# A change to a kernel

A Trainium2 kernel in Tile. Each change is traced through the code before it is run; then its result is given, and at the end why.

## The inputs

From the reference program:

~~~python
D_MODEL = 1024
BATCH = 1
SEQ = 256
DEPTH = 1
CHUNK = 64
Q_BLOCK = 128
MEM_LEN = 256
MEM_HEADS = 4
MEM_DIM = D_MODEL // MEM_HEADS
FOX_DIM = 64
FOX_W = D_MODEL // 4
FOX_HEADS = FOX_W // FOX_DIM
DIFF_QK_DIM = 32
DIFF_V_DIM = 2 * DIFF_QK_DIM
DIFF_W = D_MODEL // 4
DIFF_HEADS = DIFF_W // DIFF_V_DIM
HGRN_DIM = 128
HGRN_W = D_MODEL - FOX_W - DIFF_W
HGRN_HEADS = HGRN_W // HGRN_DIM
MIX_W = FOX_W + DIFF_W + HGRN_W
IN_SIZES = (FOX_W, FOX_W, FOX_W, FOX_HEADS, DIFF_W, DIFF_W, DIFF_W, HGRN_W, HGRN_W, HGRN_W, HGRN_W)
IN_W = sum(IN_SIZES)
N_EXPERTS = 16
N_GROUPS = 4
EXPERTS_PER_GROUP = N_EXPERTS // N_GROUPS
TOP_K = 2
EXPERT_FF = D_MODEL // 2
ALPHA = (2 * DEPTH) ** 0.25
BETA = (8 * DEPTH) ** -0.25
LN_EPS = 1e-5
kernel_name = 'hybrid_fox_diff_hgrn2_moe_encoder'
_drawn_inputs = setup_inputs
def setup_inputs(seed: int = 0) -> dict:
    key = jax.random.key(seed)
    ks = jax.random.split(key, 26)
    f32 = jnp.float32
    def nrm(k, shape, scale):
        return jax.random.normal(k, shape, f32) * scale
    d = D_MODEL
    return {
        'x': nrm(ks[0], (BATCH, SEQ, d), 1.0),
        'mem': nrm(ks[1], (BATCH, MEM_LEN, d), 1.0),
        'ln_in_g': 1.0 + nrm(ks[2], (d,), 0.02),
        'ln_in_b': nrm(ks[3], (d,), 0.02),
        'w_in': nrm(ks[4], (DEPTH, d, IN_W), d ** -0.5),
        'fox_fb': jax.random.uniform(ks[5], (DEPTH, FOX_HEADS), f32, 1.0, 3.0),
        'lam_q1': nrm(ks[6], (DEPTH, DIFF_QK_DIM), 0.1),
        'lam_k1': nrm(ks[7], (DEPTH, DIFF_QK_DIM), 0.1),
        'lam_q2': nrm(ks[8], (DEPTH, DIFF_QK_DIM), 0.1),
        'lam_k2': nrm(ks[9], (DEPTH, DIFF_QK_DIM), 0.1),
        'diff_norm_g': 1.0 + nrm(ks[10], (DEPTH, DIFF_V_DIM), 0.02),
        'hgrn_lb': nrm(ks[11], (DEPTH, HGRN_W), 0.1),
        'hgrn_norm_g': 1.0 + nrm(ks[12], (DEPTH, HGRN_DIM), 0.02),
        'w_out': nrm(ks[13], (DEPTH, MIX_W, d), BETA * MIX_W ** -0.5),
        'mem_wq': nrm(ks[14], (DEPTH, d, d), d ** -0.5),
        'mem_wk': nrm(ks[15], (DEPTH, d, d), d ** -0.5),
        'mem_wv': nrm(ks[16], (DEPTH, d, d), d ** -0.5),
        'mem_wo': nrm(ks[17], (DEPTH, d, d), BETA * d ** -0.5),
        'router_w': nrm(ks[18], (d, N_EXPERTS), d ** -0.5),
        'router_b': nrm(ks[19], (N_EXPERTS,), 0.01),
        'w1': nrm(ks[20], (DEPTH, N_EXPERTS, d, EXPERT_FF), d ** -0.5),
        'w3': nrm(ks[21], (DEPTH, N_EXPERTS, d, EXPERT_FF), d ** -0.5),
        'w2': nrm(ks[22], (DEPTH, N_EXPERTS, EXPERT_FF, d), BETA * EXPERT_FF ** -0.5),
        'ln_g': 1.0 + nrm(ks[23], (DEPTH, 3, d), 0.02),
        'ln_b': nrm(ks[24], (DEPTH, 3, d), 0.02),
    }
def setup_inputs(seed=0):
    import zlib
    import numpy as np
    out = dict(_drawn_inputs(seed))
    spreads = {}
    factors = {'lam_q1': 2.692,
     'lam_k1': 2.687,
     'lam_k2': 8.0,
     'diff_norm_g': 3.487,
     'hgrn_norm_g': 3.507}
    for name, (base, spread) in spreads.items():
        noise = np.random.default_rng([zlib.crc32(name.encode()), seed]).standard_normal(out[name].shape)
        drawn = base * np.exp(spread * noise) if base else spread * noise
        out[name] = jnp.asarray(drawn.astype(out[name].dtype))
    for name, factor in factors.items():
        out[name] = (out[name] * factor).astype(out[name].dtype)
    return out
~~~

## The kernel

This version passes the check below. Parts that the changes do not touch are left out, as marked.

~~~python
import math
from contextlib import ExitStack
import concourse.bass as bass
import concourse.tile as tile
from concourse import mybir
from concourse.masks import make_identity
from concourse._compat import with_exitstack
F32 = mybir.dt.float32
F32R = mybir.dt.float32r
BF = mybir.dt.bfloat16
I32 = mybir.dt.int32
AF = mybir.ActivationFunctionType
OP = mybir.AluOpType
AX = mybir.AxisListType
PSUM = bass.MemoryType.PSUM
P = 128
T = 256
D = 1024
KT = 8
# ... lines 20 to 22 left out
ALPHA = 2.0 ** 0.25
IALPHA = 1.0 / ALPHA
EPS = 1e-5
LAM_INIT = 0.2
NEG = -1e30
SLOT = 8 * 260
# ... lines 29 to 37 left out
):
    nc = tc.nc
    V, S, G, TE = nc.vector, nc.scalar, nc.gpsimd, nc.tensor
    def tap(name, ap):
        if dbg is not None and name in dbg:
            nc.sync.dma_start(dbg[name], ap)
    x, mem, w_in, w_out = x[0], mem[0], w_in[0], w_out[0]
    mem_wq, mem_wk, mem_wv, mem_wo = mem_wq[0], mem_wk[0], mem_wv[0], mem_wo[0]
    w1, w3, w2 = w1[0], w3[0], w2[0]
    out = out[0]
    const = ctx.enter_context(tc.tile_pool(name="const", bufs=1))
    small = ctx.enter_context(tc.tile_pool(name="small", bufs=4))
    keep = ctx.enter_context(tc.tile_pool(name="keep", bufs=1))
    ringa = ctx.enter_context(tc.tile_pool(name="ringa", bufs=1))
    p1 = ctx.enter_context(tc.tile_pool(name="p1", bufs=4, space=PSUM))
    p2 = ctx.enter_context(tc.tile_pool(name="p2", bufs=2, space=PSUM))
    xa_ctx = ExitStack()
# ... lines 55 to 61 stand in the diff
    def ring():
        pool, tag = slots[ring_pos[0] % len(slots)]
        ring_pos[0] += 1
        slot_n[0] += 1
        return pool.tile([P, SLOT], F32, tag=tag, name=f"w_{slot_n[0]}")
# ... lines 67 to 73 stand in the diff
    def ps1(name):
        cnt[0] += 1
        return p1.tile([P, 512], F32, tag="p1", name=f"{name}_{cnt[0]}")
    def ps2(name):
        cnt[0] += 1
        return p2.tile([P, 1024], F32, tag="p2", name=f"{name}_{cnt[0]}")
    xz = keep.tile([P, 2, D], F32, tag="xz", name="xz")
    for tb in range(2):
        nc.sync.dma_start(xz[:, tb, :], x[tb * P:(tb + 1) * P, :])
# ... lines 83 to 88 left out
    S.dma_start(vecs[65:66, 0:64], diff_norm_g)
    S.dma_start(vecs[65:66, 64:128], diff_norm_g)
    def load_w(src, c0, n):
        t = ring()
        nc.sync.dma_start(
            t[:, :KT * n].rearrange("p (k n) -> p k n", k=KT),
# ... lines 95 to 100 stand in the diff
    make_identity(nc, identb)
    epsc = const.tile([P, 2], F32, tag="epsc", name="epsc")
    G.memset(epsc[:, 0:1], EPS)
    G.memset(epsc[:, 1:2], EPS * IALPHA * IALPHA)
    rowU = mix.tile([P, 2, P], F32, tag="rowU", name="rowU")
    G.memset(rowU, 1.0)
    G.affine_select(out=rowU[:, 0, :], in_=rowU[:, 0, :], compare_op=OP.is_ge, fill=0.0,
                    base=0, pattern=[[1, P]], channel_multiplier=-1)
    rowG = mix.tile([P, 2, P], F32, tag="rowG", name="rowG")
    G.memset(rowG, 8.0)
    G.affine_select(out=rowG[:, 1, :], in_=rowG[:, 1, :], compare_op=OP.is_gt, fill=0.0,
# ... lines 112 to 115 left out
        G.affine_select(out=foxm[:, i, 1, :], in_=foxm[:, i, 1, :], compare_op=OP.is_ge,
                        fill=NEG, base=0, pattern=[[-1, P]], channel_multiplier=1)
    dfm = mix.tile([P, 3, P], BF, tag="dfm", name="dfm")
# ... lines 119 to 121 left out
    LEVELS = [128, 64, 32, 16, 8, 4, 2]
    lmask = {}
    for B in LEVELS:
# ... lines 125 to 128 left out
        G.affine_select(out=m, in_=m, compare_op=OP.is_ge, fill=0.0, base=0,
                        pattern=[[-B, P // B], [0, B]], channel_multiplier=1)
        G.affine_select(out=m, in_=m, compare_op=OP.is_ge, fill=0.0, base=h - 1,
                        pattern=[[B, P // B], [0, B]], channel_multiplier=-1)
        lmask[B] = m.rearrange("p a b -> p (a b)")
    ones_seg = mix.tile([P, 8, 64], BF, tag="ones_seg", name="ones_seg")
# ... lines 135 to 138 left out
    G.affine_select(out=strict[:, 0, :], in_=strict[:, 0, :], compare_op=OP.is_gt, fill=0.0,
                    base=0, pattern=[[1, P]], channel_multiplier=-1)
    iota1 = const.tile([P, CAP], F32, tag="iota1", name="iota1")
    G.iota(iota1, pattern=[[1, CAP]], base=1, channel_multiplier=0,
           allow_small_or_imprecise_dtypes=True)
    tiew = const.tile([P, 4], F32, tag="tiew", name="tiew")
    G.iota(tiew, pattern=[[-1, 4]], base=4, channel_multiplier=0,
           allow_small_or_imprecise_dtypes=True)
    iota16 = const.tile([P, NE], F32, tag="iota16", name="iota16")
    G.iota(iota16, pattern=[[1, NE]], base=0, channel_multiplier=0,
           allow_small_or_imprecise_dtypes=True)
# ... lines 150 to 154 left out
    fb = const.tile([P, 4], F32, tag="fb", name="fb")
    G.dma_start(fb, fox_fb.to_broadcast([P, 4]))
    lamv = const.tile([P, 4, 32], F32, tag="lamv", name="lamv")
# ... lines 158 to 163 left out
    dg8 = const.tile([P, 1], F32, tag="dg8", name="dg8")
# ... lines 165 to 169 left out
    def bcast_rows(ln, gb):
        for i in range(2):
            src = (ln_in_g, ln_in_b)[i].unsqueeze(0) if ln < 0 else (ln_g, ln_b)[i][0, ln:ln + 1, :]
            row = keep.tile([1, D], F32, tag="row", name=f"row{ln}_{i}")
            G.dma_start(row, src)
            G.partition_broadcast(gb[:, i, :], row)
        return gb
    def rsqrt(dst, v, eps_ap, eps, n):
        l = sm([P, n], "rs_l")
        S.activation(l, v, AF.Ln, bias=eps_ap)
        S.activation(dst, l, AF.Exp, scale=-0.5)
        a = sm([P, n], "rs_a")
        V.scalar_tensor_tensor(a, v, eps, dst, op0=OP.add, op1=OP.mult)
# ... lines 183 to 190 left out
        mv = sm([P, 2], "mv")
# ... lines 192 to 195 left out
    def do_split(full, a, k0, k1, c0, c1):
        hi, lo = a
        S.copy(hi[:, k0:k1, c0:c1], full)
        V.tensor_sub(lo[:, k0:k1, c0:c1], full, hi[:, k0:k1, c0:c1].bitcast(F32))
    def to_T(src, ln, a, tb, full=None, raw=False):
        ps = ps2("tr")
        for kt in range(KT):
            TE.transpose(ps[:, kt * P:(kt + 1) * P], src[:, kt * P:(kt + 1) * P], ident)
        c0, c1 = tb * P, (tb + 1) * P
        for half in range(2):
            k0, k1 = half * 4, half * 4 + 4
            if full is None:
                cnt[0] += 1
                f = xa.tile([P, 4, P], F32, tag="tf", name=f"tf_{cnt[0]}", bufs=2)
            else:
                f = full[:, k0:k1, c0:c1]
            if raw:
                i = ps[:, half * 512:(half + 1) * 512].rearrange("p (k t) -> p k t", k=4)
                if half == 0:
                    S.copy(f, i)
                else:
                    V.tensor_copy(f, i)
            else:
                for kt in range(k0, k1):
                    if half == 0:
                        S.activation(f[:, kt - k0, :], ps[:, kt * P:(kt + 1) * P], AF.Identity,
                                     scale=gcol(ln, kt), bias=bcol(ln, kt))
                    else:
                        V.tensor_scalar(f[:, kt - k0, :], ps[:, kt * P:(kt + 1) * P],
                                        gcol(ln, kt), bcol(ln, kt), op0=OP.mult, op1=OP.add)
            if a is not None:
                do_split(f, a, k0, k1, c0, c1)
    def split_w(wt):
        t, n = wt
        cnt[0] += 1
        wh = xa.tile([P, SLOT], F32R, tag="wh", name=f"wh_{cnt[0]}", bufs=2)
        wl = xa.tile([P, SLOT], F32R, tag="wl", name=f"wl_{cnt[0]}", bufs=2)
        for half in range(2):
            sl = slice(half * 4 * n, (half + 1) * 4 * n)
            S.copy(wh[:, sl], t[:, sl])
            V.tensor_sub(wl[:, sl], t[:, sl], wh[:, sl].bitcast(F32))
        return tuple(a[:, :KT * n].rearrange("p (k n) -> p k n", k=KT) for a in (wh, wl))
    def proj_a(o, w, cb, a):
        wh, wl = w
        ah, al = a
        c = slice(cb * P, (cb + 1) * P)
        for kt in range(KT):
            TE.matmul(o, wh[:, kt, c], ah[:, kt, :], start=(kt == 0), stop=False)
# ... lines 244 to 266 stand in the diff
        to_T(z, -1, hT, tb)
# ... lines 268 to 330 stand in the diff
    A01 = hA[:, 1024:1536].rearrange("p (n t) -> p n t", n=4)
    G.memset(hA[:, :1024], 0.0)
    def bc(ap, n):
        return ap.to_broadcast(list(ap.shape[:-1]) + [n])
    def apply_level(Sps, mask):
        V.copy_predicated(A, mask.bitcast(mybir.dt.int16).unsqueeze(1).to_broadcast([P, 8, P]),
                          Sps.rearrange("p (n t) -> p n t", n=8))
    def level_x(B):
        X = w6(f"X{B}")[:, :1024]
        cf = hc.rearrange("p a t -> p (a t)")
        hB = B // 2
        xv = X.rearrange("p (n b) -> p n b", b=B)
        cv = cf.rearrange("p (n b) -> p n b", b=B)
        kv = hk.rearrange("p a t -> p (a t)").rearrange("p (n b) -> p n b", b=B)
# ... lines 345 to 355 stand in the diff
            s01 = sm([P, 4, 1], "s01")
            V.tensor_add(s01, cv[:, :, 63:64], cv[:, :, 127:128])
            V.tensor_sub(xv[:, :, :64], bc(s01, 64), cv[:, :, :64])
            V.tensor_sub(xv[:, :, 64:128], bc(cv[:, :, 127:128], 64), cv[:, :, 64:128])
            V.tensor_copy(xv[:, :, 128:192], cv[:, :, 128:192])
            V.tensor_add(xv[:, :, 192:256], cv[:, :, 192:256], bc(cv[:, :, 191:192], 64))
            S.activation(X, X, AF.Exp)
# ... lines 363 to 388 stand in the diff
            if tb == 0:
                TE.matmul(po[:, c], A[:, 2 * n, :], hv[:, 0, c], start=True, stop=True)
            else:
                TE.matmul(po[:, c], A01[:, n, :], hv[:, 0, c], start=True, stop=False)
                TE.matmul(po[:, c], A[:, 2 * n + 1, :], hv[:, 1, c], start=False, stop=True)
        sq = w6("hsq")
        ss = sm([P, 4], "hss")
        pov = po.rearrange("p (n d) -> p n d", n=4)
        S.activation(sq[:, :512], po, AF.Square, scale=math.sqrt(1.0 / 128))
        V.reduce_sum(ss, sq[:, :512].rearrange("p (n d) -> p n d", n=4), axis=AX.X)
        rs = sm([P, 4], "hrs")
        rsqrt(rs, ss, epsc[:, 0:1], EPS, 4)
        yo = sq[:, 512:1024]
        V.tensor_mul(yo.rearrange("p (n d) -> p n d", n=4), pov, bc(rs.unsqueeze(2), P))
        V.tensor_mul(yo, yo, hgs[:, tb, :])
        pt = ps1("hyT")
        for n in range(4):
# ... lines 406 to 439 stand in the diff
        nm = sm([P, nh], name + "nm")
        V.tensor_scalar_mul(nm, mx, -scale)
        se = sm([P, nh], name + "se")
        for i in range(nh):
            S.activation(dst_view[:, i], ps_view[:, i], AF.Exp, scale=scale,
                         bias=nm[:, i:i + 1], accum_out=se[:, i:i + 1])
# ... lines 446 to 454 stand in the diff
        banks = [psl[:, par * 512:par * 512 + 2 * ns] for par in range(2)]
        for par in range(2):
            bv = banks[par]
            mrhs = foxm[:, :, 1, :] if tb == 0 else foxm.rearrange("p a b t -> p (a b t)")
            TE.matmul(bv if tb else bv.rearrange("p (a t) -> p a t", a=2), identb, mrhs,
                      start=True, stop=False)
        for pr in range(2):
            for par in range(2):
                rows = slice(64 * par, 64 * par + 64)
                TE.matmul(banks[par][:, pr * ns:(pr + 1) * ns], fq[rows, pr, tq], fk[rows, pr, :ns],
                          start=False, stop=False)
        for pr in range(2):
            for par in range(2):
                hd = 2 * pr + par
# ... lines 469 to 477 left out
        psv = psl.rearrange("p (a c) -> p a c", a=2)[:, :, :2 * ns].rearrange(
            "p a (b s) -> p a b s", b=2)
        mx = sm([P, 2, 2], "fmx")
        V.reduce_max(mx, psv, axis=AX.X)
# ... lines 482 to 485 left out
        for hh in range(4):
            S.activation(pv[:, hh, :], psv[:, hh // 2, hh % 2, :], AF.Exp, scale=0.125,
                         bias=nm[:, hh:hh + 1], accum_out=se[:, hh:hh + 1])
        r = sm([P, 4], "fr")
        V.reciprocal(r, se)
        for hh in range(4):
            V.tensor_scalar(pv[:, hh, :], pv[:, hh, :], r[:, hh:hh + 1], None, op0=OP.mult)
        for sb in range(tb + 1):
            pt = ps1("fpt")
            for hh in range(4):
                TE.transpose(pt[:, hh * P:(hh + 1) * P], pv[:, hh, sb * P:(sb + 1) * P], ident)
            ptv = pt.rearrange("p (h t) -> p h t", h=4)
            if sb == 0:
# ... lines 499 to 582 stand in the diff
        S.activation(rs, rs, AF.Exp, scale=-0.5)
        V.tensor_mul(a, ms, rs)
# ... lines 585 to 647 stand in the diff
        for hd in range(4):
            for kk in range(2):
                TE.matmul(psl[:, hd * 256:(hd + 1) * 256], qT[:, 2 * hd + kk, tq],
                          kT[:, 2 * hd + kk, :], start=(kk == 0), stop=(kk == 1))
        pv = Pm[:, 4 * tb:4 * tb + 4, :]
        r = softmax_rows(psl.rearrange("p (h s) -> p h s", h=4), pv, 4, 1.0 / 16, "m")
        for hd in range(4):
            V.tensor_scalar(pv[:, hd, :], pv[:, hd, :], r[:, hd:hd + 1], None, op0=OP.mult)
        for sb in range(2):
            pt = ps1("mpt")
            for hd in range(4):
# ... lines 659 to 663 left out
        for g in range(2):
            pa = ps1("ma")
            for dd in range(4):
                d = 4 * g + dd
                for sb in range(2):
                    TE.matmul(pa[:, dd * P:(dd + 1) * P], mv[:, sb, d * P:(d + 1) * P],
                              PmT[:, tb, sb, d // 2, :], start=(sb == 0), stop=(sb == 1))
            cnt[0] += 1
            f = xa.tile([P, 4, P], F32, tag="tf", name=f"tf_{cnt[0]}", bufs=2)
            if g == 0:
                S.copy(f, pa.rearrange("p (k t) -> p k t", k=4))
# ... lines 675 to 681 stand in the diff
    scores = sm([P, 2, NE], "scores")
    lg = ps1("lg")
    for tb in range(2):
        ln_norm(xz[:, tb, :], 1, EPSA)
        to_T(xz[:, tb, :], 1, None, tb, full=h2T)
        rp = ps1("rp")
        for g in range(4):
            for k2 in range(2):
                kt = 2 * g + k2
                TE.matmul(rp[32 * g:32 * g + 32, :P], rw[:, kt, :], h2T[:, kt, tb * P:(tb + 1) * P],
                          start=(k2 == 0), stop=(k2 == 1), tile_position=(0, 32 * g))
        rs = xa.tile([P, 4, P], F32, tag="tf", name=f"rs_{tb}", bufs=2)[:, 0, :]
# ... lines 694 to 696 left out
        V.reduce_sum(z, lg[:, tb * P:(tb + 1) * P].rearrange("p (g e) -> p e g", g=4)[:, :NE, :],
                     axis=AX.X)
        S.activation(z, z, AF.Exp, scale=-1.0)
# ... lines 700 to 717 left out
    V.tensor_tensor(t1, t1, t2, op=OP.max)
# ... lines 719 to 721 left out
    V.reduce_max(gm, gs, axis=AX.X)
    V.tensor_tensor(t1, gs, bc(gm.unsqueeze(2), 4), op=OP.is_ge)
    V.tensor_mul(t1, t1, tiew.unsqueeze(1).to_broadcast([P, 2, 4]))
    V.reduce_max(gm, t1, axis=AX.X)
    V.tensor_tensor(t2, t1, bc(gm.unsqueeze(2), 4), op=OP.is_equal)
# ... lines 727 to 730 left out
    V.tensor_tensor(mskg, bg, bc(t2.unsqueeze(3), 4), op=OP.mult)
    V.tensor_tensor(mskg, mskg, bc(ing.unsqueeze(3), 4), op=OP.add)
# ... lines 733 to 735 left out
    for tb in range(2):
# ... lines 737 to 747 left out
    V.reduce_sum(gsum, oh, axis=AX.X)
    V.reciprocal(gsum, gsum)
    V.tensor_tensor(gate, oh, bc(gsum.unsqueeze(2), NE), op=OP.mult)
# ... lines 751 to 753 left out
    pp = ps1("pos")
# ... lines 755 to 758 left out
    TE.matmul(pp[:, 2 * NE:3 * NE], strict[:, 1, :], selb[:, 1, :], start=False, stop=True)
    pos = const.tile([P, 2, NE], F32, tag="pos", name="pos")
    V.scalar_tensor_tensor(pos, pp[:, :2 * NE].rearrange("p (b e) -> p b e", b=2), 1.0, sel,
                           op0=OP.add, op1=OP.mult)
    cmax = sm([P, 1], "cmax")
# ... lines 764 to 769 stand in the diff
        ws = []
        for src in (w1, w3):
            for c in range(2):
                t = ring()
                tv = t[:, :2048].rearrange("p (k n) -> p k n", k=4)
                nc.sync.dma_start(tv, src[e, 512 * c:512 * c + 512, :].rearrange(
                    "(k p) n -> p k n", p=P))
                ws.append(tv)
# ... lines 778 to 783 left out
    def mt_tile(shape, name, bufs, dt=F32):
        cnt[0] += 1
        return moe.tile(shape, dt, tag=name, name=f"{name}_{cnt[0]}", bufs=bufs)
    for pr in range(NE // 2):
# ... lines 788 to 790 left out
        for tb in range(2):
# ... lines 792 to 797 left out
        for kt in range(KT):
# ... lines 799 to 802 left out
        for kt in range(KT):
            if kt < 4:
                S.activation(xgT[:, kt, :], xg[:, kt * P:(kt + 1) * P], AF.Identity,
                             scale=gcol(1, kt), bias=bcol(1, kt))
# ... lines 807 to 809 left out
        for ee in range(2):
# ... lines 811 to 842 left out
            for tb in range(2):
                cp = ps2("cp")
                for half in range(2):
                    rows = slice(64 * half, 64 * half + 64)
# ... lines 847 to 850 left out
    with tc.If(rv > CAP):
# ... lines 852 to 854 left out
        for tb in range(2):
# ... lines 856 to 862 left out
        V.tensor_scalar(go, pos, float(CAP), None, op0=OP.is_gt)
        V.tensor_mul(go, go, gate)
        V.tensor_scalar_mul(go, go, IALPHA)
        for e in range(NE):
            ws = load_expert(e)
            for tb in range(2):
# ... lines 869 to 878 left out
                tp = ps1("ohT")
                for c in range(4):
                    TE.transpose(tp[:, c * P:(c + 1) * P], hid[:, c * P:(c + 1) * P], ident)
                hT4 = mt_tile([P, 512], "ysb", 2)
                V.tensor_copy(hT4, tp)
                yp = ps2("oy")
                for half in range(2):
                    for kt in range(4):
                        TE.matmul(yp[:, half * 512:half * 512 + 512], hT4[:, kt * P:(kt + 1) * P],
                                  ws[4 + kt // 2][:, kt % 2, half * 512:half * 512 + 512],
# ... lines 889 to 894 stand in the diff
        ln_norm(z, 1, EPSA)
        V.tensor_mul(z, z, gb[:, 0, :])
        V.tensor_add(z, z, gb[:, 1, :])
        nc.sync.dma_start(out[tb * P:(tb + 1) * P, :], z)
_INS = ['x', 'mem', 'ln_in_g', 'ln_in_b', 'w_in', 'fox_fb', 'lam_q1', 'lam_k1', 'lam_q2', 'lam_k2',
        'diff_norm_g', 'hgrn_norm_g', 'w_out', 'mem_wq', 'mem_wk', 'mem_wv', 'mem_wo',
        'router_w', 'router_b', 'w1', 'w3', 'w2', 'ln_g', 'ln_b']
_OUTS = [((1, 256, 1024), 'float32')]
def kernel(**inputs):
# ... lines 904 to 910 left out
    for name in _INS:
        a = _np.ascontiguousarray(inputs[name])
        arrays[f"in_{name}_dram"] = a
        args.append(nc.dram_tensor(f"in_{name}_dram", a.shape, _mybir.dt.from_np(a.dtype), kind="ExternalInput").ap())
    for i, (shape, dtype) in enumerate(_OUTS):
        dt = _mybir.dt.from_np(_np.dtype(dtype))
        args.append(nc.dram_tensor(f"out_{i}_dram", shape, dt, kind="ExternalOutput").ap())
# ... lines 918 to 922 left out
~~~

## The check

Each version is built for the chip and then run in the instruction-level simulator with its race detector on. The run must end, and the outputs must be finite and agree with the reference within bounds. A version can fail by a data race, a semaphore race, a deadlock, NaN or inf, wrong values, a read of memory that it has not written, or a refusal by the build. The simulator fills memory that was never written with NaN and refuses most reads of bytes that still belong to an earlier tile. Tile gives a tile its slot at its first write; tiles of one tag take their slots in the order in which the code first writes them, while other ready work may be reordered; a deadlock over slots is found when the kernel is built. The race detector takes semaphore waits and drains, with what follows from them, as order. Queue order serves between TensorE's matmuls and transposes, except in the row-tile case below; on another engine it does not order a compute instruction's write after an earlier compute instruction's read, whatever the distance. It also counts as data races, when nothing orders them, two engines on one PSUM bank and 32-partition quadrant, reads included; two matmuls from different row tiles of one tiling mode into one bank and quadrant; and two Pool instructions in which different Q7 cores both read or both write the same 16 partitions, the cores being counted from each operand's start partition. A wait on an engine's compute instruction covers its earlier compute instructions. Most reads of SBUF or PSUM bytes last written under another tensor's name are refused, padding included.

## Change 1, to the kernel above

~~~diff
--- before.py
+++ after.py
@@ -55,7 +55,7 @@
     xa = xa_ctx.enter_context(tc.tile_pool(name="xa", bufs=1))
     mix_ctx = ExitStack()
     mix = mix_ctx.enter_context(tc.tile_pool(name="mix", bufs=1, side="right"))
-    NA = 4
+    NA = 3
     slots = [(ringa, f"wa{i}") for i in range(NA)]
     ring_pos = [0]
     slot_n = [0]
@@ -67,7 +67,7 @@
     cnt = [0]
     def t8(dt=F32):
         cnt[0] += 1
-        return xa.tile([P, KT, T], dt, tag="t8", name=f"t8_{cnt[0]}", bufs=6)
+        return xa.tile([P, KT, T], dt, tag="t8", name=f"t8_{cnt[0]}", bufs=7)
     def sm(shape, name, dt=F32):
         cnt[0] += 1
         return small.tile(shape, dt, tag=f"sm_{'_'.join(map(str, shape))}_{dt}", name=f"{name}_{cnt[0]}")
@@ -95,6 +95,7 @@
             src[:, c0:c0 + n].rearrange("(k p) n -> p k n", p=P),
         )
         return t, n
+    S.preload_act_table_set("natural_log_exp_and_others")
     ident = const.tile([P, P], F32, tag="ident", name="ident")
     make_identity(nc, ident)
     identb = const.tile([P, P], BF, tag="identb", name="identb")
@@ -244,23 +245,185 @@
             TE.matmul(o, wh[:, kt, c], al[:, kt, :], start=False, stop=False)
         for kt in range(KT):
             TE.matmul(o, wl[:, kt, c], ah[:, kt, :], start=False, stop=(kt == KT - 1))
-    def proj_b(o, w, tb, a):
+    def proj_b(o, w, tb, a, order=range(KT)):
         wh, wl = w
         ah, al = a
         c = slice(tb * P, (tb + 1) * P)
-        for kt in range(KT):
-            TE.matmul(o, ah[:, kt, c], wh[:, kt, :], start=(kt == 0), stop=False)
+        order = list(order)
+        for kt in order:
+            TE.matmul(o, ah[:, kt, c], wh[:, kt, :], start=(kt == order[0]), stop=False)
             TE.matmul(o, al[:, kt, c], wh[:, kt, :], start=False, stop=False)
-        for kt in range(KT):
-            TE.matmul(o, ah[:, kt, c], wl[:, kt, :], start=False, stop=(kt == KT - 1))
+        for kt in order:
+            TE.matmul(o, ah[:, kt, c], wl[:, kt, :], start=False, stop=(kt == order[-1]))
+    LOGEXP, SILU = "natural_log_exp_and_others", "silu_and_others"
+    def preload(name):
+        tc.keep_in_program_order(S.preload_act_table_set(name))
     def pair():
         return t8(F32R), t8(F32R)
-    W = {}
-    for name, c0 in (("hq0", 1540), ("hq1", 1796)):
-        W[name] = load_w(w_in, c0, 256)
+    jobs = []
+    n_load, n_split = [0], [0]
+    def add_job(src, c0, n, fn):
+        jobs.append([src, c0, n, fn, None])
+    def ahead(loads, splits):
+        while n_load[0] < min(loads, len(jobs)):
+            j = jobs[n_load[0]]
+            j[4] = load_w(*j[:3])
+            n_load[0] += 1
+        while n_split[0] < min(splits, len(jobs)):
+            j = jobs[n_split[0]]
+            j[4] = split_w(j[4])
+            n_split[0] += 1
+    done = [0]
+    def run(n=1):
+        for _ in range(n):
+            i = done[0]
+            ahead(i + 4, i + 2)
+            jobs[i][3](jobs[i][4])
+            done[0] += 1
+    def rows2(t):
+        return t.rearrange("p k t -> p (k t)").rearrange("p (b c) -> p b c", b=2)
+    def job_a(dst, a, evac):
+        def fn(w):
+            ps = ps1("pa")
+            for cb in range(2):
+                proj_a(ps[:, cb * T:(cb + 1) * T], w, cb, a)
+            evac(dst, ps.rearrange("p (a t) -> p a t", a=2))
+        return fn
+    def job_b(dst, a, evac):
+        def fn(w):
+            ps = ps1("pb")
+            for tb in range(2):
+                proj_b(ps[:, tb * 256:(tb + 1) * 256], w, tb, a)
+            evac(dst, ps.rearrange("p (a t) -> p a t", a=2))
+        return fn
+    def silu(dst, src):
+        S.activation(dst, src, AF.Silu)
     hT = pair()
+    memT = pair()
+    kT = t8()
+    hq = mix.tile([P, 4, T], F32, tag="hq", name="hq")
+    hk = mix.tile([P, 4, T], F32, tag="hk", name="hk")
+    hc = mix.tile([P, 4, T], F32, tag="hc", name="hc")
+    hv = mix.tile([P, 2, 512], F32, tag="hv", name="hv")
+    hgs = mix.tile([P, 2, 512], F32, tag="hgs", name="hgs")
+    fq = mix.tile([P, 2, T], F32, tag="fq", name="fq")
+    fk = mix.tile([P, 2, T], F32, tag="fk", name="fk")
+    fv = mix.tile([P, 2, 256], F32, tag="fv", name="fv")
+    dq = mix.tile([P, 2, T], F32, tag="dq", name="dq")
+    dk = mix.tile([P, 2, T], F32, tag="dk", name="dk")
+    dv = mix.tile([P, 2, 256], F32, tag="dv", name="dv")
+    lf = sm([P, 2, 4], "lf")
+    def w6(name, dt=F32):
+        cnt[0] += 1
+        return mix.tile([P, 1536], dt, tag="w6", name=f"{name}_{cnt[0]}", bufs=4)
+    def job_hf(i):
+        def fn(w):
+            ps = ps1("hf")
+            for cb in range(2):
+                proj_a(ps[:, cb * T:(cb + 1) * T], w, cb, hT)
+            if i == 0:
+                preload(LOGEXP)
+            psv = ps.rearrange("p (a t) -> p a t", a=2)
+            t = w6("hfe")
+            e = t[:, :512].rearrange("p (a t) -> p a t", a=2)
+            l = t[:, 512:1024].rearrange("p (a t) -> p a t", a=2)
+            k = hk[:, 2 * i:2 * i + 2, :]
+            S.activation(e, psv, AF.Abs)
+            S.activation(e, e, AF.Exp, scale=-1.0)
+            S.activation(e, e, AF.Ln, bias=1.0)
+            V.scalar_tensor_tensor(l, psv, 0.0, e, op0=OP.min, op1=OP.subtract)
+            V.scalar_tensor_tensor(k, psv, -1.0, l, op0=OP.mult, op1=OP.add)
+            S.activation(k, k, AF.Exp)
+            V.tensor_tensor_scan(hc[:, 2 * i:2 * i + 2, :].rearrange("p a t -> p (a t)"),
+                                 ones_seg.rearrange("p a b -> p (a b)"),
+                                 l.rearrange("p a t -> p (a t)"), 0.0, op0=OP.mult, op1=OP.add)
+        return fn
+    def job_fv(w):
+        for tb in range(2):
+            ps = ps1("fv")
+            proj_b(ps[:, :260], w, tb, hT)
+            V.tensor_copy(fv[:, tb, :], ps[:, :256])
+            V.tensor_add(lf[:, tb, :], ps[:, 256:260], fb)
+        fe = sm([P, 2, 4], "fe")
+        S.activation(fe, lf, AF.Abs)
+        S.activation(fe, fe, AF.Exp, scale=-1.0)
+        S.activation(fe, fe, AF.Ln, bias=1.0)
+        V.scalar_tensor_tensor(lf, lf, 0.0, fe, op0=OP.min, op1=OP.subtract)
+    mv_holder = []
+    def job_mv(i):
+        def fn(w):
+            if not mv_holder:
+                mv_holder.append(rows2(t8()))
+            job_b(mv_holder[0][:, :, 256 * i:256 * i + 256], memT, V.tensor_copy)(w)
+        return fn
+    def job_mk(i):
+        return job_a(kT[:, 2 * i:2 * i + 2, :], memT, S.copy)
+    for i in range(2):
+        add_job(mem_wk, 256 * i, 256, job_mk(i))
+    for i in range(2):
+        add_job(w_in, 1540 + 256 * i, 256, job_a(hq[:, 2 * i:2 * i + 2, :], hT, silu))
+    for i in range(2):
+        add_job(w_in, 3076 + 256 * i, 256, job_b(hgs[:, :, 256 * i:256 * i + 256], hT, silu))
+    for i in range(2):
+        add_job(w_in, 2052 + 256 * i, 256, job_hf(i))
+    for i in range(2):
+        add_job(w_in, 2564 + 256 * i, 256, job_b(hv[:, :, 256 * i:256 * i + 256], hT, V.tensor_copy))
+    add_job(w_in, 0, 256, job_a(fq, hT, S.copy))
+    add_job(w_in, 256, 256, job_a(fk, hT, S.copy))
+    add_job(w_in, 512, 260, job_fv)
+    add_job(w_in, 772, 256, job_a(dq, hT, S.copy))
+    add_job(w_in, 1028, 256, job_a(dk, hT, S.copy))
+    add_job(w_in, 1284, 256, job_b(dv, hT, V.tensor_copy))
+    def res_jobs(wsrc, a, order):
+        zp = []
+        def half(i, tb, w):
+            if not zp:
+                zp.extend([ps2("z0"), ps2("z1")])
+            c = slice(256 * i, 256 * i + 256)
+            proj_b(zp[tb][:, c], w, tb, a, order)
+            V.scalar_tensor_tensor(xz[:, tb, c], zp[tb][:, c], IALPHA, h[:, tb, c],
+                                   op0=OP.mult, op1=OP.add)
+        hold = []
+        def job(i):
+            def fn(w):
+                if i < 2:
+                    half(i, 0, w)
+                    half(i, 1, w)
+                elif i == 2:
+                    half(2, 0, w)
+                    hold.append(w)
+                else:
+                    half(3, 0, w)
+                    half(2, 1, hold[0])
+                    half(3, 1, w)
+            return fn
+        for i in range(4):
+            add_job(wsrc, 256 * i, 256, job(i))
+    for i in range(2, 4):
+        add_job(mem_wk, 256 * i, 256, job_mk(i))
+    yTs, h1T, at, qT = [], [], [], []
+    for i in range(3):
+        add_job(mem_wv, 256 * i, 256, job_mv(i))
+    res_jobs(w_out, yTs, (4, 5, 6, 7, 0, 1, 2, 3))
+    add_job(mem_wv, 768, 256, job_mv(3))
+    def job_mq(i):
+        def fn(w):
+            if not qT:
+                qT.append(t8())
+            job_a(qT[0][:, 2 * i:2 * i + 2, :], h1T, S.copy)(w)
+        return fn
+    for i in range(4):
+        add_job(mem_wq, 256 * i, 256, job_mq(i))
+    res_jobs(mem_wo, at, range(KT))
     h = keep.tile([P, 2, D], F32, tag="h", name="h")
-    gb = bcast_rows(-1, t8().rearrange("p k t -> p (k t)").rearrange("p (b c) -> p b c", b=2))
+    mt = rows2(t8())
+    for tb in range(2):
+        nc.sync.dma_start(mt[:, tb, :], mem[tb * P:(tb + 1) * P, :])
+    ahead(2, 0)
+    for tb in range(2):
+        to_T(mt[:, tb, :], 0, memT, tb, raw=True)
+    ahead(3, 1)
+    gb = bcast_rows(-1, rows2(t8()))
     for tb in range(2):
         z = xz[:, tb, :]
         ln_norm(z, 0, EPS)
@@ -268,63 +431,7 @@
     for tb in range(2):
         G.tensor_mul(h[:, tb, :], xz[:, tb, :], gb[:, 0, :])
         G.tensor_add(h[:, tb, :], h[:, tb, :], gb[:, 1, :])
-    tap("h0", h)
-    hq = mix.tile([P, 4, T], F32, tag="hq", name="hq")
-    hk = mix.tile([P, 4, T], F32, tag="hk", name="hk")
-    hc = mix.tile([P, 4, T], F32, tag="hc", name="hc")
-    hv = mix.tile([P, 2, 512], F32, tag="hv", name="hv")
-    hgs = mix.tile([P, 2, 512], F32, tag="hgs", name="hgs")
-    def w6(name, dt=F32):
-        cnt[0] += 1
-        return mix.tile([P, 1536], dt, tag="w6", name=f"{name}_{cnt[0]}", bufs=4)
-    for i, c0 in ((0, 2564 + 512), (1, 2564 + 512 + 256)):
-        W[f"hg{i}"] = load_w(w_in, c0, 256)
-    for i in range(2):
-        w = split_w(W[f"hq{i}"])
-        ps = ps1("hq")
-        for cb in range(2):
-            proj_a(ps[:, cb * T:(cb + 1) * T], w, cb, hT)
-        S.activation(hq[:, 2 * i:2 * i + 2, :], ps.rearrange("p (a t) -> p a t", a=2), AF.Silu)
-    for i in range(2):
-        w = split_w(W[f"hg{i}"])
-        ps = ps1("hg")
-        for tb in range(2):
-            proj_b(ps[:, tb * 256:(tb + 1) * 256], w, tb, hT)
-        S.activation(hgs[:, :, i * 256:(i + 1) * 256], ps.rearrange("p (a t) -> p a t", a=2), AF.Silu)
-    for i in range(2):
-        W[f"hf{i}"] = load_w(w_in, 2052 + 256 * i, 256)
-    hl = w6("hl")[:, :1024].rearrange("p (a t) -> p a t", a=4)
-    for i in range(2):
-        w = split_w(W[f"hf{i}"])
-        ps = ps1("hf")
-        for cb in range(2):
-            proj_a(ps[:, cb * T:(cb + 1) * T], w, cb, hT)
-        psv = ps.rearrange("p (a t) -> p a t", a=2)
-        e = w6("hfe")[:, :512].rearrange("p (a t) -> p a t", a=2)
-        l = hl[:, 2 * i:2 * i + 2, :]
-        k = hk[:, 2 * i:2 * i + 2, :]
-        S.activation(e, psv, AF.Abs)
-        S.activation(e, e, AF.Exp, scale=-1.0)
-        S.activation(e, e, AF.Ln, bias=1.0)
-        V.scalar_tensor_tensor(l, psv, 0.0, e, op0=OP.min, op1=OP.subtract)
-        V.scalar_tensor_tensor(k, psv, -1.0, l, op0=OP.mult, op1=OP.add)
-        S.activation(k, k, AF.Exp)
-        V.tensor_tensor_scan(hc[:, 2 * i:2 * i + 2, :].rearrange("p a t -> p (a t)"),
-                             ones_seg.rearrange("p a b -> p (a b)"),
-                             l.rearrange("p a t -> p (a t)"), 0.0, op0=OP.mult, op1=OP.add)
-    for i in range(2):
-        W[f"hi{i}"] = load_w(w_in, 2564 + 256 * i, 256)
-    for i in range(2):
-        w = split_w(W[f"hi{i}"])
-        ps = ps1("hi")
-        for tb in range(2):
-            proj_b(ps[:, tb * 256:(tb + 1) * 256], w, tb, hT)
-        V.tensor_copy(hv[:, :, i * 256:(i + 1) * 256], ps.rearrange("p (a t) -> p a t", a=2))
-    tap("hq", hq)
-    tap("hk", hk)
-    tap("hc", hc)
-    tap("hv", hv)
-    tap("hgs", hgs)
+    run(8)
     yT = t8()
     hA = w6("hA")
     A = hA[:, :1024].rearrange("p (n t) -> p n t", n=8)
@@ -345,11 +452,11 @@
         qv = hq.rearrange("p a t -> p (a t)").rearrange("p (n b) -> p n b", b=B)
         if B <= 64:
             mid = cv[:, :, hB - 1:hB]
-            V.tensor_sub(xv[:, :, :hB], bc(mid, hB), cv[:, :, :hB])
-            V.tensor_sub(xv[:, :, hB:], cv[:, :, hB:], bc(mid, hB))
+            G.tensor_sub(xv[:, :, :hB], bc(mid, hB), cv[:, :, :hB])
+            G.tensor_sub(xv[:, :, hB:], cv[:, :, hB:], bc(mid, hB))
             S.activation(X, X, AF.Exp)
         elif B == 128:
-            V.tensor_sub(xv[:, :, :64], bc(cv[:, :, 63:64], 64), cv[:, :, :64])
+            G.tensor_sub(xv[:, :, :64], bc(cv[:, :, 63:64], 64), cv[:, :, :64])
             S.activation(xv[:, :, :64], xv[:, :, :64], AF.Exp)
             S.activation(xv[:, :, 64:], cv[:, :, 64:], AF.Exp)
         else:
@@ -363,26 +470,28 @@
         V.tensor_mul(xv[:, :, :hB], xv[:, :, :hB], kv[:, :, :hB])
         V.tensor_mul(xv[:, :, hB:], xv[:, :, hB:], qv[:, :, hB:])
         return X
-    sp = ps2("Sd")
-    kf, qf = (a.rearrange("p a t -> p (a t)") for a in (hk, hq))
-    for n in range(8):
-        c = slice(n * P, (n + 1) * P)
-        TE.matmul(sp[:, c], kf[:, c], qf[:, c], start=True, stop=True)
-    apply_level(sp, identb)
-    X = level_x(256)
-    sp1 = ps1("S256")
-    for n in range(4):
-        TE.matmul(sp1[:, n * P:(n + 1) * P], X[:, n * T:n * T + P], X[:, n * T + P:(n + 1) * T],
-                  start=True, stop=True)
-    S.copy(A01, sp1.rearrange("p (n t) -> p n t", n=4))
-    for B in LEVELS:
+    def hgrn_diag():
+        sp = ps2("Sd")
+        kf, qf = (a.rearrange("p a t -> p (a t)") for a in (hk, hq))
+        for n in range(8):
+            c = slice(n * P, (n + 1) * P)
+            TE.matmul(sp[:, c], kf[:, c], qf[:, c], start=True, stop=True)
+        apply_level(sp, identb)
+    def hgrn_256():
+        X = level_x(256)
+        sp1 = ps1("S256")
+        for n in range(4):
+            TE.matmul(sp1[:, n * P:(n + 1) * P], X[:, n * T:n * T + P], X[:, n * T + P:(n + 1) * T],
+                      start=True, stop=True)
+        S.copy(A01, sp1.rearrange("p (n t) -> p n t", n=4))
+    def hgrn_level(B):
         X = level_x(B)
         sp = ps2(f"S{B}")
         for n in range(8):
             c = slice(n * P, (n + 1) * P)
             TE.matmul(sp[:, c], X[:, c], X[:, c], start=True, stop=True)
         apply_level(sp, lmask[B])
-    for tb in range(2):
+    def hgrn_out(tb):
         po = ps1("ho")
         for n in range(4):
             c = slice(n * P, (n + 1) * P)
@@ -406,34 +515,6 @@
             TE.transpose(pt[:, n * P:(n + 1) * P], yo[:, n * P:(n + 1) * P], ident)
         V.tensor_scalar(yT[:, 4:8, tb * P:(tb + 1) * P], pt.rearrange("p (n t) -> p n t", n=4),
                         vc[:, 64:65], None, op0=OP.mult)
-    for name, c0, n in (("fq", 0, 256), ("fk", 256, 256), ("fv", 512, 260)):
-        W[name] = load_w(w_in, c0, n)
-    fq = mix.tile([P, 2, T], F32, tag="fq", name="fq")
-    fk = mix.tile([P, 2, T], F32, tag="fk", name="fk")
-    fv = mix.tile([P, 2, 256], F32, tag="fv", name="fv")
-    for name, dst in (("fq", fq), ("fk", fk)):
-        w = split_w(W[name])
-        ps = ps1(name)
-        for cb in range(2):
-            proj_a(ps[:, cb * T:(cb + 1) * T], w, cb, hT)
-        S.copy(dst, ps.rearrange("p (a t) -> p a t", a=2))
-    w = split_w(W["fv"])
-    lf = sm([P, 2, 4], "lf")
-    for tb in range(2):
-        ps = ps1("fv")
-        proj_b(ps[:, :260], w, tb, hT)
-        V.tensor_copy(fv[:, tb, :], ps[:, :256])
-        V.tensor_add(lf[:, tb, :], ps[:, 256:260], fb)
-    fe = sm([P, 2, 4], "fe")
-    S.activation(fe, lf, AF.Abs)
-    S.activation(fe, fe, AF.Exp, scale=-1.0)
-    S.activation(fe, fe, AF.Ln, bias=1.0)
-    V.scalar_tensor_tensor(lf, lf, 0.0, fe, op0=OP.min, op1=OP.subtract)
-    tap("lf", lf)
-    L = w6("L").rearrange("p (h a t) -> p h a t", h=4, a=3)
-    for hd in range(4):
-        V.tensor_scalar(L[:, hd, 0:2, :], rowU, lf[:, 0, hd:hd + 1], None, op0=OP.mult)
-        V.tensor_scalar(L[:, hd, 2, :], rowU[:, 0, :], lf[:, 1, hd:hd + 1], None, op0=OP.mult)
     def softmax_rows(ps_view, dst_view, nh, scale, name):
         mx = sm([P, nh], name + "mx")
         V.reduce_max(mx, ps_view, axis=AX.X)
@@ -446,9 +527,18 @@
         r = sm([P, nh], name + "r")
         V.reciprocal(r, se)
         return r
-    PT0 = w6("PT0")[:, :1024].rearrange("p (h t) -> p h t", h=4)
-    PT1 = w6("PT1")[:, :512].rearrange("p (h t) -> p h t", h=4)
-    for tb in range(2):
+    fox = {}
+    def fox_bias():
+        L = w6("L").rearrange("p (h a t) -> p h a t", h=4, a=3)
+        for hd in range(4):
+            G.tensor_scalar(L[:, hd, 0:2, :], rowU, lf[:, 0, hd:hd + 1], None, op0=OP.mult)
+            G.tensor_scalar(L[:, hd, 2, :], rowU[:, 0, :], lf[:, 1, hd:hd + 1], None, op0=OP.mult)
+        fox["L"] = L
+        PT = w6("PT")
+        fox["PT0"] = PT[:, :1024].rearrange("p (h t) -> p h t", h=4)
+        fox["PT1"] = PT[:, 1024:1536].rearrange("p (h t) -> p h t", h=4)
+    def fox_block(tb):
+        L, PT0, PT1 = fox["L"], fox["PT0"], fox["PT1"]
         ns = P * (tb + 1)
         psl = ps2("fl")
         tq = slice(tb * P, (tb + 1) * P)
@@ -499,84 +589,77 @@
                 S.copy(PT0[:, :, tq], ptv)
             else:
                 V.tensor_copy(PT1, ptv)
-    for pr in range(2):
-        py = ps1("fy")
-        for par in range(2):
-            hd, hh = 2 * pr + par, 2 * par + pr
-            o = py[64 * par:64 * par + 64, :T]
-            TE.matmul(o, fv[:, 0, hd * 64:(hd + 1) * 64], PT0[:, hh, :], start=True, stop=False)
-            TE.matmul(o[:, P:T], fv[:, 1, hd * 64:(hd + 1) * 64], PT1[:, hh, :],
-                      start=False, stop=True)
-        V.tensor_copy(yT[:, pr, :], py[:, :T])
-    for name, c0 in (("dq", 772), ("dk", 1028), ("dv", 1284)):
-        W[name] = load_w(w_in, c0, 256)
-    dq = mix.tile([P, 2, T], F32, tag="dq", name="dq")
-    dk = mix.tile([P, 2, T], F32, tag="dk", name="dk")
-    dv = mix.tile([P, 2, 256], F32, tag="dv", name="dv")
-    for name, dst in (("dq", dq), ("dk", dk)):
-        w = split_w(W[name])
-        ps = ps1(name)
-        for cb in range(2):
-            proj_a(ps[:, cb * T:(cb + 1) * T], w, cb, hT)
-        S.copy(dst, ps.rearrange("p (a t) -> p a t", a=2))
-    w = split_w(W["dv"])
-    ps = ps1("dv")
-    for tb in range(2):
-        proj_b(ps[:, tb * 256:(tb + 1) * 256], w, tb, hT)
-    V.tensor_copy(dv, ps.rearrange("p (a t) -> p a t", a=2))
-    lp = sm([P, 2, 32], "lp")
-    V.tensor_mul(lp[:, 0, :], lamv[:, 0, :], lamv[:, 1, :])
-    V.tensor_mul(lp[:, 1, :], lamv[:, 2, :], lamv[:, 3, :])
-    ls = sm([P, 2], "ls")
-    V.reduce_sum(ls, lp, axis=AX.X)
-    S.activation(ls, ls, AF.Exp)
-    lam = sm([P, 1], "lam")
-    V.scalar_tensor_tensor(lam, ls[:, 0:1], LAM_INIT, ls[:, 1:2], op0=OP.add, op1=OP.subtract)
+    def fox_out():
+        PT0, PT1 = fox["PT0"], fox["PT1"]
+        for pr in range(2):
+            py = ps1("fy")
+            for par in range(2):
+                hd, hh = 2 * pr + par, 2 * par + pr
+                o = py[64 * par:64 * par + 64, :T]
+                TE.matmul(o, fv[:, 0, hd * 64:(hd + 1) * 64], PT0[:, hh, :], start=True, stop=False)
+                TE.matmul(o[:, P:T], fv[:, 1, hd * 64:(hd + 1) * 64], PT1[:, hh, :],
+                          start=False, stop=True)
+            V.tensor_copy(yT[:, pr, :], py[:, :T])
     DSC = 32 ** -0.5
-    blk1 = mix.tile([P, P], F32, tag="blk1", name="blk1")
-    G.memset(blk1, 0.0)
-    for i in range(2):
-        G.memset(blk1[64 * i:64 * i + 64, 64 * i:64 * i + 64], 1.0 / 64)
-    for j in range(2):
+    dst = {}
+    def diff_prep():
+        lp = sm([P, 2, 32], "lp")
+        V.tensor_mul(lp[:, 0, :], lamv[:, 0, :], lamv[:, 1, :])
+        V.tensor_mul(lp[:, 1, :], lamv[:, 2, :], lamv[:, 3, :])
+        ls = sm([P, 2], "ls")
+        V.reduce_sum(ls, lp, axis=AX.X)
+        S.activation(ls, ls, AF.Exp)
+        lam = sm([P, 1], "lam")
+        V.scalar_tensor_tensor(lam, ls[:, 0:1], LAM_INIT, ls[:, 1:2], op0=OP.add, op1=OP.subtract)
+        dst["lam"] = lam
+    def diff_head(hd):
+        lam = dst["lam"]
+        j, hj = hd // 2, hd % 2
+        psl = ps2("dl")
+        for m in range(2):
+            TE.matmul(psl[:, m * 512:m * 512 + 384], identb, dfm.rearrange("p a t -> p (a t)"),
+                      start=True, stop=False)
+        for m in range(2):
+            i = 2 * hj + m
+            rows = slice(32 * i, 32 * i + 32)
+            bv = psl[:, m * 512:m * 512 + 384]
+            TE.matmul(bv[:, 0:128], dq[rows, j, 0:128], dk[rows, j, 0:128],
+                      start=False, stop=False, tile_position=(32 * i, 0))
+            TE.matmul(bv[:, 128:384], dq[rows, j, 128:256], dk[rows, j, :],
+                      start=False, stop=True, tile_position=(32 * i, 0))
+        e = w6("de")[:, :768].rearrange("p (m c) -> p m c", m=2)
+        psv = psl.rearrange("p (m c) -> p m c", m=2)
+        rr = []
+        for tb in range(2):
+            c = slice(0, 128) if tb == 0 else slice(128, 384)
+            rr.append(softmax_rows(psv[:, :, c], e[:, :, c], 2, DSC, f"d{tb}"))
+        for tb in range(2):
+            c = slice(0, 128) if tb == 0 else slice(128, 384)
+            r2 = sm([P, 1], "r2")
+            V.tensor_mul(r2, rr[tb][:, 1:2], lam)
+            V.tensor_scalar(e[:, 1, c], e[:, 1, c], r2, None, op0=OP.mult)
+            V.scalar_tensor_tensor(e[:, 0, c], e[:, 0, c], rr[tb][:, 0:1], e[:, 1, c],
+                                   op0=OP.mult, op1=OP.subtract)
+        dT = w6("dT")[:, :384]
+        pt = ps1("dpt")
+        for q, c0 in enumerate((0, 128, 256)):
+            TE.transpose(pt[:, q * P:(q + 1) * P], e[:, 0, c0:c0 + P], ident)
+        S.copy(dT, pt[:, :384])
         dyp = ps1("dy")
-        for hj in range(2):
-            hd = 2 * j + hj
-            psl = ps2("dl")
-            for m in range(2):
-                i = 2 * hj + m
-                rows = slice(32 * i, 32 * i + 32)
-                bv = psl[:, m * 512:m * 512 + 384]
-                TE.matmul(bv, identb, dfm.rearrange("p a t -> p (a t)"), start=True, stop=False)
-                TE.matmul(bv[:, 0:128], dq[rows, j, 0:128], dk[rows, j, 0:128],
-                          start=False, stop=False, tile_position=(32 * i, 0))
-                TE.matmul(bv[:, 128:384], dq[rows, j, 128:256], dk[rows, j, :],
-                          start=False, stop=True, tile_position=(32 * i, 0))
-            e = w6("de")[:, :768].rearrange("p (m c) -> p m c", m=2)
-            psv = psl.rearrange("p (m c) -> p m c", m=2)
-            rr = []
-            for tb in range(2):
-                c = slice(0, 128) if tb == 0 else slice(128, 384)
-                rr.append(softmax_rows(psv[:, :, c], e[:, :, c], 2, DSC, f"d{tb}"))
-            dT = w6("dT")[:, :384]
-            pt = ps1("dpt")
-            for tb in range(2):
-                c = slice(0, 128) if tb == 0 else slice(128, 384)
-                r2 = sm([P, 1], "r2")
-                V.tensor_mul(r2, rr[tb][:, 1:2], lam)
-                V.tensor_scalar(e[:, 1, c], e[:, 1, c], r2, None, op0=OP.mult)
-                V.scalar_tensor_tensor(e[:, 0, c], e[:, 0, c], rr[tb][:, 0:1], e[:, 1, c],
-                                       op0=OP.mult, op1=OP.subtract)
-            for q, c0 in enumerate((0, 128, 256)):
-                TE.transpose(pt[:, q * P:(q + 1) * P], e[:, 0, c0:c0 + P], ident)
-            S.copy(dT, pt[:, :384])
-            o = dyp[64 * hj:64 * hj + 64, :T]
-            TE.matmul(o, dv[:, 0, hd * 64:(hd + 1) * 64], dT[:, 0:256], start=True, stop=False)
-            TE.matmul(o[:, P:T], dv[:, 1, hd * 64:(hd + 1) * 64], dT[:, 256:384],
-                      start=False, stop=True)
-        sq = w6("dsq")
-        S.activation(sq[:, :T], dyp[:, :T], AF.Square)
+        rows = slice(64 * hj, 64 * hj + 64)
+        o = dyp[rows, :T]
+        TE.matmul(o, dv[:, 0, hd * 64:(hd + 1) * 64], dT[:, 0:256], start=True, stop=False)
+        TE.matmul(o[:, P:T], dv[:, 1, hd * 64:(hd + 1) * 64], dT[:, 256:384],
+                  start=False, stop=True)
+        if hj == 0:
+            dst[j] = w6("dy")
+        S.copy(dst[j][rows, :T], o)
+    def diff_norm(j):
+        sq = dst[j]
+        y, s2 = sq[:, :T], sq[:, 1024:1024 + T]
+        V.tensor_mul(s2, y, y)
         pm = ps1("dms")
-        TE.matmul(pm[:, :T], blk1, sq[:, :T], start=True, stop=True)
+        TE.matmul(pm[:, :T], blk1, s2, start=True, stop=True)
         ms, rs, a = sq[:, 256:512], sq[:, 512:768], sq[:, 768:1024]
         V.tensor_scalar_add(ms, pm[:, :T], EPS)
         S.activation(rs, ms, AF.Ln)
@@ -585,63 +668,76 @@
         V.tensor_mul(a, a, rs)
         V.tensor_scalar(a, a, -0.5, 1.5, op0=OP.mult, op1=OP.add)
         V.tensor_mul(rs, rs, a)
-        V.scalar_tensor_tensor(yT[:, 2 + j, :], dyp[:, :T], dg8, rs, op0=OP.mult, op1=OP.mult)
+        V.scalar_tensor_tensor(yT[:, 2 + j, :], y, dg8, rs, op0=OP.mult, op1=OP.mult)
+    blk1 = mix.tile([P, P], F32, tag="blk1", name="blk1")
+    G.memset(blk1, 0.0)
+    for i in range(2):
+        G.memset(blk1[64 * i:64 * i + 64, 64 * i:64 * i + 64], 1.0 / 64)
+    def split_y(k0):
+        if not yTs:
+            yTs.extend(pair())
+        do_split(yT[:, k0:k0 + 2, :], yTs, k0, k0 + 2, 0, T)
+    hgrn_256()
+    run()
+    hgrn_diag()
+    hgrn_level(128)
+    run()
+    hgrn_level(64)
+    run()
+    hgrn_level(32)
+    hgrn_level(16)
+    run()
+    hgrn_level(8)
+    run()
+    hgrn_level(4)
+    hgrn_level(2)
+    run()
+    hgrn_out(0)
+    fox_bias()
+    run()
+    hgrn_out(1)
+    fox_block(0)
+    run()
+    fox_block(1)
+    diff_prep()
+    run()
+    diff_head(0)
+    fox_out()
+    run()
+    diff_head(1)
+    split_y(4)
+    split_y(6)
+    split_y(0)
+    run()
+    diff_head(2)
+    diff_norm(0)
+    run()
+    diff_head(3)
+    run()
+    diff_norm(1)
+    split_y(2)
     tap("yT", yT)
-    mt = xz
-    memT = pair()
-    for tb in range(2):
-        nc.sync.dma_start(mt[:, tb, :], mem[tb * P:(tb + 1) * P, :])
-        to_T(mt[:, tb, :], 0, memT, tb, raw=True)
-    kT = t8()
-    for i in range(4):
-        w = split_w(load_w(mem_wk, 256 * i, 256))
-        ps = ps1("mk")
-        for cb in range(2):
-            proj_a(ps[:, cb * T:(cb + 1) * T], w, cb, memT)
-        S.copy(kT[:, 2 * i:2 * i + 2, :], ps.rearrange("p (a t) -> p a t", a=2))
-    yTs = pair()
-    for g in range(4):
-        do_split(yT[:, 2 * g:2 * g + 2, :], yTs, 2 * g, 2 * g + 2, 0, T)
     mix_ctx.close()
-    def proj_res(wsrc, a):
-        zp = [ps2("z0"), ps2("z1")]
-        for i in range(4):
-            w = split_w(load_w(wsrc, 256 * i, 256))
-            c = slice(256 * i, 256 * i + 256)
-            for tb in range(2):
-                proj_b(zp[tb][:, c], w, tb, a)
-                V.scalar_tensor_tensor(xz[:, tb, c], zp[tb][:, c], IALPHA, h[:, tb, c],
-                                       op0=OP.mult, op1=OP.add)
     EPSA = EPS * IALPHA * IALPHA
     def residual(ln):
-        gb = bcast_rows(ln, t8().rearrange("p k t -> p (k t)").rearrange("p (b c) -> p b c", b=2))
+        gb = bcast_rows(ln, rows2(t8()))
         for tb in range(2):
             G.tensor_mul(h[:, tb, :], xz[:, tb, :], gb[:, 0, :])
             G.tensor_add(h[:, tb, :], h[:, tb, :], gb[:, 1, :])
-    proj_res(w_out, yTs)
-    h1T = pair()
+    run(4)
+    h1T.extend(pair())
     for tb in range(2):
         ln_norm(xz[:, tb, :], 1, EPSA)
         to_T(xz[:, tb, :], 0, h1T, tb)
+    run()
     residual(0)
     tap("h1", h)
-    mv = t8().rearrange("p k t -> p (k t)").rearrange("p (b c) -> p b c", b=2)
-    for i in range(4):
-        w = split_w(load_w(mem_wv, 256 * i, 256))
-        ps = ps1("mv")
-        for tb in range(2):
-            proj_b(ps[:, tb * 256:(tb + 1) * 256], w, tb, memT)
-        V.tensor_copy(mv[:, :, 256 * i:256 * i + 256], ps.rearrange("p (a t) -> p a t", a=2))
-    qT = t8()
-    for i in range(4):
-        w = split_w(load_w(mem_wq, 256 * i, 256))
-        ps = ps1("mq")
-        for cb in range(2):
-            proj_a(ps[:, cb * T:(cb + 1) * T], w, cb, h1T)
-        S.copy(qT[:, 2 * i:2 * i + 2, :], ps.rearrange("p (a t) -> p a t", a=2))
+    run(4)
+    mv = mv_holder[0]
+    qT = qT[0]
     Pm = t8()
     PmT = t8().rearrange("p k t -> p (k t)").rearrange("p (b s h t) -> p b s h t", b=2, s=2, h=4)
-    at = pair()
+    at.extend(pair())
     for tb in range(2):
         tq = slice(tb * P, (tb + 1) * P)
         psl = ps2("ml")
@@ -675,7 +771,7 @@
             else:
                 V.tensor_copy(f, pa.rearrange("p (k t) -> p k t", k=4))
             do_split(f, at, 4 * g, 4 * g + 4, tb * P, (tb + 1) * P)
-    proj_res(mem_wo, at)
+    run(4)
     n2 = xz
     h2T = t8()
     biased = sm([P, 2, NE], "biased")
@@ -764,6 +860,7 @@
     V.reduce_max(cmax, pp[:, 2 * NE:3 * NE], axis=AX.X)
     cmaxi = const.tile([P, 1], I32, tag="cmaxi", name="cmaxi")
     V.tensor_copy(cmaxi, cmax)
+    preload(SILU)
     NB = 11
     slots[:] = slots + [(moe, f"wb{i}") for i in range(NB)]
     def load_expert(e):
@@ -889,6 +986,7 @@
                                   start=(kt == 0), stop=(kt == 3))
                 V.scalar_tensor_tensor(h[:, tb, :], yp, go[:, tb, e:e + 1], h[:, tb, :],
                                        op0=OP.mult, op1=OP.add)
+    preload(LOGEXP)
     gb = bcast_rows(2, moe.tile([P, 2, D], F32, tag="gb", name="gb2"))
     for tb in range(2):
         z = h[:, tb, :]
~~~

### Trace

1. The hunks, in order.
 - `NA = 3`: raw weight slots `wa0..wa2`, each with bufs=1.
 - `t8` goes from bufs 6 to 7.
 - `S.preload_act_table_set` is added before `ident`.
 - `proj_b` gains an `order`. A job list (`add_job`, `ahead`, `run`) replaces the load/split/matmul blocks. `hq..dv` are allocated early, and `mem` is staged in a `t8` tile instead of `xz`.
 - The inline projections become `run(8)`.
 - `level_x` subtractions move from V to G, and the hgrn stages become functions.
 - The fox code becomes functions: `L` is built on G, and `PT0`/`PT1` share one `w6` tile.
 - The diff code is per head, `dyp` is copied into a `w6` tile `dst[j]`, and `blk1` moves.
 - The residual projections become `res_jobs`, with `hold`.
 - Two more table preloads go around the expert phase.

2. Space. `ringa` loses one slot of 8*260*4 = 8320 B. `t8` gains 8*256*4 = 8192 B. The net is -128 B per partition, and the `mix` tags keep their sizes. This closes.

3. Job indices. mk0-1 are 0-1, hq 2-3, hg 4-5, hf 6-7, hv 8-9, fq 10, fk 11, fv 12, dq 13, dk 14, dv 15, mk2-3 16-17, mv0-2 18-20, w_out 21-24, mv3 25, mq 26-29, wo 30-33. `run(8)` covers 0-7. The thirteen single `run()` calls from `hgrn_256()` to `diff_head(3)` cover 8-20. Then 4, 1, 4 and 4 reach 33, which is all 34.
 Producers against readers: `hgrn_out(0)` comes after job 13 and needs `hv` (8, 9). `fox_bias` needs `lf` (12). `fox_block(0)` comes after 14 and needs `fq`, `fk`. `diff_head(0)` comes after 16 and needs 13-15. Attention needs `kT` (0, 1, 16, 17), `mv` (18-20, 25) and `qT`. Each is written earlier under its own name.

4. Raw ring. Do three slots hold `ahead(i + 4, i + 2)`? The start loads 0, 1, 2 and splits 0. `run` 0 loads 3 into slot 0, whose only reader, split 0, is already emitted, and then splits 1. In the middle, at i=10, job 13 goes to slot 1, last held by job 10, whose split was emitted in `run` 9. At the end, i=30 loads 33 over 30, which was split in run 29. Unsplit tiles are i+1, i+2, i+3: exactly three. It closes.

5. Split ring, `wh`/`wl` with bufs=2. Ordinarily i and i+1 are live. The exception is `hold.append(w)`: job 23's split is read again in job 24 by `half(2, 1, hold[0])`. `run` of 24 first calls `ahead(28, 26)`, which emits split 25. With 23 and 24 live, does split 25 deadlock or overwrite 23?
 Its first `S.copy(wh...)` must wait for the release of 23, which depends on every access to 23, the later-coded matmuls included. Those matmuls need splits 23 and 24 (done), `at`/`yTs` data and the PSUM tiles `zp`. `half(3, 0, w)` waits on V's read of `half(2, 0)` in the same bank, coded earlier. `half(2, 1)` opens the second bank of z1, which no one has touched yet in this group. None of this needs split 25, or anything that ACT or DVE does after it. `half(3, 1)` needs V's evacuation of `half(2, 1)`. If that sits behind `V.tensor_sub(wl_25)` on DVE, the latter needs, of these matmuls, only 23's. No cycle, and no overwrite. In the last group (30-33) there is no job 34 to split.

6. `t8` with 7 slots, by first write: mt, memT hi/lo, gb, hT hi/lo, kT. That is seven at once, with mt and gb freeing by themselves. yT takes one of those. yTs needs two, and hT frees after job 15. mv at job 18 gives memT 2, kT, yT, yTs 2, mv = 7, which fits. After `split_y(2)` yT goes. h1T follows job 24 (yTs free). The next gb comes after job 25, memT's last reader. Then qT, Pm, PmT and at: kT, mv, qT, Pm, PmT, at 2 = 7, once gb and h1T are freed by already coded readers. It closes.

7. `w6` with 4 slots. X tiles: hA plus one X, with the older ones draining. `hgrn_out(1)`: hA, L, hsq. PT is first written only inside `fox_block(0)`. `diff_head(0)` comes before `fox_out`: PT, de, dT, dy = 4, and L was last read in `fox_block(1)`. `diff_head(2)`: dst[0], de, dT, dst[1] = 4, before `diff_norm(0)`. The scratch of `fox_block` stands in left-out lines; with L and PT it has room for two. It closes on what is printed.

8. `small` tags. `[P,1]`: `lam` stays live across four heads, with r2 using the other three slots. `[P,2]`: two softmaxes per head keep r0 and r1; the second needs mx, nm, se and r1, and r1 can take mx's slot because mx is dead after `nm`. It closes.

9. G operands. `G.tensor_sub(xv[:, :, :hB], bc(mid, hB), cv[...])` and `G.tensor_scalar(L..., rowU, lf...)` touch SBUF only, fp32, starting at partition 0. The Trainium skill forbids GpSimd PSUM, and `hc`, `rowU`, `lf` are not PSUM. Cores see identical partition splits, so consecutive Pool instructions stay within each core's own 16 partitions. `S.activation(X, X, AF.Exp)` reads across engines, which Tile synchronises. The `blk1` memsets at partition 64 overlap the full memset from partition 0 with different cores; they overlap in bytes, so Tile has a write-after-write dependency to wait on. It closes.

10. `diff_head` PSUM. Bank m gets `identb` with K=128, then two matmuls at row tile 32*(2*hj+m). Within a bank the 32-row matmuls share one row tile; the other row tile goes to the other bank. A new `psl` takes its slot only after the softmax readers of the old one. `dyp` is a fresh bank per head; only `dyp[rows, :T]` is written, and `S.copy(dst[j][rows, :T], o)` reads exactly those rows. `V.tensor_mul(s2, y, y)` reads rows 0-63 from head 2j and 64-127 from head 2j+1, both written. s2 occupies columns 1024-1279 of 1536, clear of ms, rs and a at 256-1023. It closes.

11. Accumulation flags. `proj_b` starts at `order[0]` and stops at `order[-1]`, and the al matmul has start=False. In `zp` two 256-column groups share a bank, but the groups run one after another. The next group's first_mm clears bits, not data, as the Trainium skill's PSUM page states. So V still reads right sums.

12. Values. `job_hf` repeats the old formula with l in the same tile. `split_y(4)`, `(6)`, `(0)` follow `hgrn_out` and `fox_out`; `split_y(2)` follows both `diff_norm` calls. `xz` keeps x's normalised rows until `h` is built, and is overwritten by job 21 onward under tracked dependencies. The lists `yTs`, `h1T`, `at` are filled before the jobs unpack them, and `qT = qT[0]` comes after the last mq job. Closed.

13. Expert ring. Slots become 3 + 11 = 14. The overflow loop uses `ws[4 + kt // 2]`, six tiles per expert, so two experts need 12. The prefetch lines of the main loop are left out.

14. Preloads. `tc.keep_in_program_order` and `preload_act_table_set` are builder calls whose behaviour is not printed. In job 6 the pinned point follows split 7, which needs only job 5's matmuls. No stall is seen.

15. Weighing. No fault was followed to failure. The riskiest access is job 24's late read of the held split 23 behind split 25's slot request; the PE work in `half(2, 1, hold[0])` needs nothing from split 25, so the slot is released. A pass is forecast, the remaining doubt being slot pressure in left-out lines.

Verdict before the run: it passes the check (chance of passing: 80 in 100).

### Result

The version passed the check.

## Why change 1 passed

A near version read memory that it had not written, or went out of bounds:

~~~text
RuntimeError: Attempt to read data for sbuf tensor dy_180_1915 (id: 215) accessed memory that's potentially conflicting with
  - dT_157_1795 (line 318, id: 196)
~~~

From that version to this one:

~~~diff
--- before.py
+++ after.py
@@ -653,8 +653,8 @@
                   start=False, stop=True)
         if hj == 0:
-            dst["y"] = w6("dy")
-        S.copy(dst["y"][rows, :T], o)
+            dst[j] = w6("dy")
+        S.copy(dst[j][rows, :T], o)
     def diff_norm(j):
-        sq = dst["y"]
+        sq = dst[j]
         y, s2 = sq[:, :T], sq[:, 1024:1024 + T]
         V.tensor_mul(s2, y, y)
~~~

The two versions differ only in how they file the tile that carries a head pair's output from `diff_head` to `diff_norm`. The calls run `diff_head(2)`, then `diff_norm(0)`. Head 2 has `hj == 0`, so it makes the `dy` tile of pair 1 while pair 0 has not been normalised. `dst[j] = w6("dy")` files it under 1, and `sq = dst[j]` still finds pair 0's tile. Heads 0 and 1 wrote rows 0-63 and 64-127 of its columns 0-255, before `V.tensor_mul(s2, y, y)` reads all 128 rows.

In the near version `dst["y"]` was rebound by head 2. `diff_norm(0)` then read pair 1's tile, of which only head 2's rows 0-63 were written at that point of the code. Rows 64-127 still held an earlier tile of the shared `w6` tag, which fits the message's `dy_180_1915` against `dT_157_1795`. The message does not name the reading instruction; `V.tensor_mul(s2, y, y)` is likely. The rule that most reads of bytes last written under another tensor's name are refused comes from the check, and the message shows it applied.

The kernel before the change kept `dyp` local to each `j` and normalised it before the next pair. Holding two `dy` tiles also fits: `dst[0]`, `de`, `dT` and `dst[1]` fill the four `w6` slots, since `PT` was last read in `fox_out`.

On a chip. No chip run of this version is shown, and a pass in the simulator leaves that open.

The trace in hindsight. Steps 7 and 10 carried the pass: step 7 counted "dst[0], de, dT, dst[1] = 4, before `diff_norm(0)`", and step 10 found both row halves of `y` written. Neither stated that the key `j` is what keeps `diff_head(2)` from replacing pair 0's tile, and step 15 ranked the held split 23 as riskiest instead.

Step 14 is false where it says split 7 "needs only job 5's matmuls": `split_w` also reads job 7's raw tile, so it needs that load as well. The conclusion of that step stands. Step 1 is too broad where it says that the `level_x` subtractions move from V to G: those of the branch for B = 256 stay on V.

Steps 7 and 13 rested partly on left-out lines, and step 14 on builder calls whose behaviour is not printed. The pass settles for the simulator that the slots suffice, that the preloads build and that split 25 does not deadlock.

To carry over. When a loop is unrolled into interleaved calls that pass a tile through a dictionary, check in call order that no later producer rebinds the key before the earlier consumer reads it, and that every row read was written in that same tile.
